# A change to a kernel

A Trainium2 kernel in Tile. Each change is traced through the code before it is run; then its result is given, and at the end why.

## The inputs

From the reference program:

~~~python
D_MODEL = 1024
BATCH = 1
SEQ = 256
DEPTH = 2
GRID_W = 64
CTX_LEN = 256
EPS = 1e-6
ROPE_THETA = 10000.0
Q_BLOCK = 128
LRU_WIDTH = 512
LRU_BLOCKS = 8
LRU_BLOCK = LRU_WIDTH // LRU_BLOCKS
CONV_W = 4
LRU_C = 8.0
MLA_HEADS = 8
MLA_Q_RANK = 256
MLA_KV_RANK = 128
MLA_NOPE = 64
MLA_ROPE = 32
MLA_V = 64
MLA_SCALE = (MLA_NOPE + MLA_ROPE) ** -0.5
GQA_HEADS = 8
GQA_KV_HEADS = 2
GQA_GROUP = GQA_HEADS // GQA_KV_HEADS
GQA_DIM = 64
GQA_SCALE = GQA_DIM ** -0.5
N_BRANCH = 3
BRANCH_W = 512
N_GROUPS = 4
EXPERTS_PER_GROUP = 8
N_EXPERTS = N_GROUPS * EXPERTS_PER_GROUP
TOP_K = 2
D_EXPERT = 256
KV_SIZES = (LRU_WIDTH, MLA_KV_RANK, MLA_ROPE, GQA_KV_HEADS * GQA_DIM, GQA_KV_HEADS * GQA_DIM)
Q_SIZES = (LRU_WIDTH, MLA_Q_RANK, GQA_HEADS * GQA_DIM, N_BRANCH * D_MODEL)
KV_SIDE = LRU_WIDTH + MLA_KV_RANK + MLA_ROPE + 2 * GQA_KV_HEADS * GQA_DIM
D_IN = KV_SIDE + LRU_WIDTH + MLA_Q_RANK + GQA_HEADS * GQA_DIM + N_BRANCH * D_MODEL
~~~

The reference program's inputs, by name, type and shape:

~~~text
x: float32 [1, 256, 1024]
c: float32 [1, 1024]
ctx: float32 [1, 256, 1024]
c_ctx: float32 [1024]
w_mod: float32 [2, 1024, 6144]
b_mod: float32 [2, 6144]
g_mix: float32 [2, 1024]
g_ffn: float32 [2, 1024]
w_in: float32 [2, 1024, 5280]
conv_w: float32 [2, 4, 512]
conv_b: float32 [2, 512]
lru_wa: float32 [2, 2, 8, 64, 64]
lru_ba: float32 [2, 2, 512]
lru_wi: float32 [2, 2, 8, 64, 64]
lru_bi: float32 [2, 2, 512]
lru_lambda: float32 [2, 2, 512]
mla_gq: float32 [2, 256]
mla_wuq: float32 [2, 256, 768]
mla_gkv: float32 [2, 128]
mla_wukv: float32 [2, 128, 1024]
gqa_gq: float32 [2, 64]
gqa_gk: float32 [2, 64]
w_branch: float32 [2, 3, 512, 1024]
w_out: float32 [2, 1024, 1024]
moe_wg: float32 [2, 1024, 4]
moe_bg: float32 [2, 4]
moe_we: float32 [2, 1024, 32]
moe_be: float32 [2, 32]
moe_w1: float32 [2, 32, 1024, 256]
moe_w3: float32 [2, 32, 1024, 256]
moe_w2: float32 [2, 32, 256, 1024]
g_final: float32 [1024]
~~~

## The kernel

This version passes the check below. Parts that the changes do not touch are left out, as marked.

~~~python
import math
import numpy as np
import concourse.bass as bass
import concourse.tile as tile
from concourse import mybir
F32 = mybir.dt.float32
F32R = mybir.dt.float32r
BF16 = mybir.dt.bfloat16
I32 = mybir.dt.int32
AF = mybir.ActivationFunctionType
ALU = mybir.AluOpType
AX = mybir.AxisListType.X
PSUM = bass.MemoryType.PSUM
D, SEQ, CTX, DEPTH = 1024, 256, 256, 2
EPS = 1e-6
CAP = 64
NE = 32
W_BLOCKS = [(0, 256), (256, 256), (512, 160), (672, 256), (928, 256), (1184, 256),
            (1440, 256), (1696, 256), (1952, 256)] + [(2208 + 256 * i, 256) for i in range(12)]
W_OFF = {}
_o = 0
for _c, _n in W_BLOCKS:
    W_OFF[_c] = (_o, _n)
    _o += 8 * _n
CI, CPM, CPG, CON, COH, CTR, CRT, CIO, CSL = 0, 128, 256, 384, 416, 448, 576, 1600, 1856
NC = 1872 + 32
SGM, SGF, SCW, SCB, SBA, SBI, SLM, SGQ, SGKV, SHQ, SHK, SBM, SBR, SWR = (
    0, 8, 16, 32, 36, 44, 52, 60, 62, 63, 64, 65, 113, 114)
NS = 114 + 8 * 36
class Net:
    def __init__(self, tc, ap, dbg=None):
        self.tc, self.nc, self.ap, self.dbg = tc, tc.nc, ap, dbg or {}
        self.fallback, self.nw, self.na = True, 3, (17, 18)
        self.wcnt = self.nx = 0
        self.nb1 = 16
    def ps(self, tag, shape=(128, 512), dt=F32, name=None):
        return self.pp.tile(list(shape), dt, tag=tag, name=name or "ps_" + tag)
    def tiny(self, shape, dt=F32, name="ty"):
        return self.ty.tile(list(shape), dt, name=name)
    def tiny1(self, shape, dt=F32, name="ty"):
        return self.ty1.tile(list(shape), dt, name=name)
    def dump(self, name, ap):
        if name in self.dbg:
            self.nc.sync.dma_start(self.dbg[name], ap)
    def mark(self, name, ins):
        if hasattr(self, "marks"):
            self.marks.append((name, ins.ins.name))
    def dumpi(self, name, i, ap):
        if name in self.dbg:
            self.nc.sync.dma_start(self.dbg[name][:, i, :], ap)
    def wblock(self, src, shape):
        n = self.wcnt % (self.nw + self.nx)
        self.wcnt += 1
        if n < self.nw:
            t = self.wp.tile([128, 2048], F32, tag="w", name="wblk")
        else:
            t = self.mo.tile([128, 2048], F32, tag="wx", name="wblk", bufs=self.nx)
        n = int(np.prod(shape))
        v = t[:, :n]
        if len(shape) == 2:
            v = v.rearrange("p (a b) -> p a b", b=shape[1])
        elif len(shape) == 3:
            v = v.rearrange("p (a b c) -> p a b c", b=shape[1], c=shape[2])
        if src is not None:
            self.nc.sync.dma_start(v, src)
        return v
    def win(self, l, c):
        off, n = W_OFF[c]
        return self.wblock(self.ap["w_in"][l, :, off:off + 8 * n].rearrange("p (k c) -> p k c", c=n), (8, n))
    def rsqrt(self, out, ms, shape):
        v = self.nc.vector
        y, t = out, self.tiny(shape, name="nt")
        v.tensor_scalar(y.bitcast(I32), ms.bitcast(I32), -0.5, 1597463007.0, op0=ALU.mult, op1=ALU.add)
        for _ in range(3):
            v.tensor_tensor(t, y, y, op=ALU.mult)
            v.scalar_tensor_tensor(t, t, -0.5, ms, op0=ALU.mult, op1=ALU.mult)
            v.scalar_tensor_tensor(y, t, 1.5, y, op0=ALU.add, op1=ALU.mult)
    def bcast_rows(self, ps, cols):
        for t, c in enumerate(cols):
            self.nc.tensor.transpose(ps[:, 128 * t:128 * t + 128], c, self.ident)
    def stat(self, p, j, off, T):
        sq = self.sqp.tile([128, 512], F32, tag="sq", name="sq")
        self.nc.scalar.activation(sq[:, :T], self.xT[:, j, off:off + T], AF.Square)
        q = j % 4
        self.nc.tensor.matmul(p[32 * q:32 * q + 32, :T], self.ones32, sq[:, :T], start=j < 4, stop=j >= 4)
    def rows(self):
        return self.sqp.tile([128, 512], F32, tag="rows", name="rows")
    def rstd(self, p, T, rows=None):
        nc, TT = self.nc, T // 128
        if rows is None:
            rows = self.rows()
            nc.vector.tensor_copy(rows[:, :T], p[:, :T])
        pc = self.ps("t", (128, 4, 128))
        for t in range(TT):
            nc.tensor.transpose(pc[:, t, :], rows[:, 128 * t:128 * t + 128], self.ident)
        ss = self.tiny([128, TT], name="ss")
        nc.vector.reduce_sum(ss, pc[:, :TT, :].rearrange("p t (c r) -> p t c r", r=32)[:, :, :, 0], axis=AX)
        ms = self.tiny([128, TT], name="ms")
        nc.vector.tensor_scalar(ms, ss, 1.0 / D, EPS, op0=ALU.mult, op1=ALU.add)
        r = self.tiny([128, TT], name="rs")
        self.rsqrt(r, ms, [128, TT])
        return r
    def rstd_b(self, r, T):
        pb = self.ps("m")
        self.bcast_rows(pb, [r[:, t:t + 1].to_broadcast([128, 128]) for t in range(T // 128)])
        return pb
    def norm(self, pb, off, T, G, SH, j, out):
        nc = self.nc
        for s in range(T // 256):
            r = 1 - s if T == 512 else 0
            c = slice(256 * s, 256 * s + 256)
            nc.vector.scalar_tensor_tensor(out[:, c], self.xT[:, j, off:off + T][:, c], G[:, j, r:r + 1], pb[:, c],
                                           op0=ALU.mult, op1=ALU.mult)
            nc.scalar.activation(out[:, c], out[:, c], AF.Identity, bias=SH[:, j, r:r + 1])
    def norm_split(self, pb, G, SH, j, hi, lo):
        nc = self.nc
        t = self.sqp.tile([128, 512], F32, tag="sq", name="hf")
        for s in range(2):
            c, sh = slice(256 * s, 256 * s + 256), SH[:, j, 1 - s:2 - s]
            nc.vector.scalar_tensor_tensor(t[:, c], self.xT[:, j, c], G[:, j, 1 - s:2 - s], pb[:, c],
                                           op0=ALU.mult, op1=ALU.mult)
            if j % 2:
                nc.scalar.activation(hi[:, c], t[:, c], AF.Identity, bias=sh)
                nc.vector.scalar_tensor_tensor(lo[:, c], t[:, c], sh, hi[:, c].bitcast(F32),
                                               op0=ALU.add, op1=ALU.subtract)
            else:
                nc.scalar.activation(t[:, c], t[:, c], AF.Identity, bias=sh)
        if j % 2 == 0:
            self.split(t, hi, lo, nc.gpsimd)
    def split(self, src, hi, lo, eng=None):
        self.nc.scalar.activation(hi, src, AF.Copy)
        if eng is None:
            self.nc.vector.tensor_tensor(lo, src, hi.bitcast(F32), op=ALU.subtract)
        else:
            self.gtt(lo, src, hi.bitcast(F32), ALU.subtract)
    def gtt(self, out, a, b, op):
        self.nc.gpsimd.tensor_tensor(out, a, b, op=op)
    def gcopy(self, out, a):
        self.nc.gpsimd.tensor_scalar(out, a, 1.0, None, op0=ALU.mult)
    def wsplit(self, w, c0, nk, m=128, eng=None):
        parts = []
        for k0 in range(0, nk, 4):
            t = self.mx.tile([128, 2, 4, 128], F32R, tag="sp", name="spl")
            hi, lo = t[:, 0, :, :m], t[:, 1, :, :m]
            self.split(w[:, k0:k0 + 4, c0:c0 + m], hi, lo, eng)
            parts += [(hi[:, k], lo[:, k]) for k in range(4)]
        return parts
    def dense(self, p, w, x, cs, first=True, last=True, mark=None):
        nk = len(x)
        for k in range(nk):
            (hi, lo), (xh, xl) = w[k], x[k]
            i = self.nc.tensor.matmul(p, hi, xh[:, cs], start=first and k == 0, stop=False)
            if k == 0 and mark:
                self.mark(mark, i)
            self.nc.tensor.matmul(p, hi, xl[:, cs], start=False, stop=False)
            self.nc.tensor.matmul(p, lo, xh[:, cs], start=False, stop=last and k == nk - 1)
    def gr(self, tag, name, dt=F32, shape=(128, 512)):
        return self.mx.tile(list(shape), dt, tag=tag, name=name)
    def gl(self, tag, name, dt=F32):
        return self.mx.tile([128, self.Tq], dt, tag="b" if tag == "a" and self.Tq == 256 else tag, name=name)
    def mod_steps(self, l, b):
        st = {}
        def step(k):
            if k == 0:
                st["p"] = self.ps("d")
            p = st["p"]
            w = self.wblock(self.ap["w_mod"][l, 128 * k:128 * k + 128, 2048 * b:2048 * b + 2048], (2048,))
            for c in range(4):
                self.nc.tensor.matmul(p[32 * c:32 * c + 32, :], self.csil[:, k, :], w[:, 512 * c:512 * c + 512],
                                      start=k == 0, stop=k == 7)
            if k == 7:
                self.mod_end(l, b, p)
        return [lambda k=k: step(k) for k in range(8)]
    def mod_first(self, l):
        nc, st = self.nc, {}
        def step(h, k2):
# ... lines 177 to 182 left out
            elif place == "t":
                w = self.gr("lt", "wm", F32, (128, 4, 512)).rearrange("p (a b) c -> p a b c", b=2)
            else:
                w = None
            c0 = 512 * h
            if w is None:
                ws = [[self.gr("z", "wm") for _ in range(2)] for _ in range(2)]
                for i in range(2):
                    for k in range(2):
                        nc.sync.dma_start(ws[i][k], self.ap["w_mod"][l, 256 * k2 + 128 * k:256 * k2 + 128 * k + 128,
                                                                     1024 * i + c0:1024 * i + c0 + 512])
            else:
                ws = [[w[:, i, k] for k in range(2)] for i in range(2)]
                for i in range(2):
# ... lines 197 to 207 left out
            m = self.sqp.tile([128, 512], F32, tag="rows", name="mrow")
# ... lines 209 to 221 left out
    def mod_end(self, l, b, p):
        nc = self.nc
        m = self.sqp.tile([128, 512], F32, tag="rows", name="mrow")
# ... lines 225 to 236 left out
        elif b == 1:
            nc.vector.tensor_scalar(M[:, 16:24, :], M[:, 16:24, :], 0.5, None, op0=ALU.mult)
        else:
            self.gain(M[:, 32:40, :], sm[:, SGF:SGF + 8])
            self.router_cols(l)
    def router_cols(self, l):
        nc, v = self.nc, self.nc.vector
        M, sm = self.modT[l], self.small[l]
        wr = sm[:, SWR:SWR + 288].rearrange("p (k c) -> p k c", c=36)
        for r in range(2 if l == 0 else 1):
            v.tensor_tensor(self.wrg[l][:, r], wr, M[:, 32:40, r:r + 1].to_broadcast([128, 8, 36]), op=ALU.mult)
        p = self.ps("t")
# ... lines 249 to 256 left out
    def gain(self, sc, g):
        for r in range(2):
            self.nc.vector.scalar_tensor_tensor(sc[:, :, r], sc[:, :, r], 1.0, g, op0=ALU.add, op1=ALU.mult)
    def proj(self, tag, w, c0, m, cs, hT, mark=None, xs=None):
        p = self.ps(tag)
        self.dense(p[:m, cs], self.wsplit(w, c0, 8, m), hT, xs or cs, mark=mark)
        return p
    def mixer(self, l, pb):
        nc, tc = self.nc, self.tc
        v, s, g = nc.vector, nc.scalar, nc.gpsimd
        sm, M = self.small[l], self.modT[l]
        full = l == 0
        lo, Tq = (0, 512) if full else (256, 256)
        self.Tq = Tq
        L, A, Z = slice(lo, 512), slice(0, 512), slice(0, Tq)
        t0 = lo // 128
        ap = self.ap
        if full:
            first = self.mod_first(0)
            for st in first[:4]:
                st()
        w = [self.win(l, 0)]
        if full:
            for st in first[4:]:
                st()
        w.append(self.win(l, 256))
        def xsplit(kh, i):
            return self.wsplit(w[i // 2][:, 4 * kh:4 * kh + 4], 128 * (i % 2), 4)
        xw = [xsplit(0, i) for i in range(3)]
        hT = []
        for j in range(8):
            hi, lw = self.gr("h", "hTh", F32R), self.gr("h", "hTl", F32R)
            self.norm_split(pb, M[:, 8:16, :], M[:, 0:8, :], j, hi, lw)
            hT.append((hi, lw))
        mods = self.mod_steps(0, 1) + self.mod_steps(0, 2) if full else self.mod_steps(1, 2)
        def domods(n):
            for _ in range(min(n, len(mods))):
                mods.pop(0)()
        bd = []
        for i in range(4):
            t = self.mx.tile([128, 4, 128], F32, tag="z" if full else "a", name="bd")
            nc.sync.dma_start(t, ap["lru_bd"][l, :, 512 * i:512 * i + 512].rearrange("p (a b) -> p a b", b=128))
            bd.append(t)
        xc = []
        ps = [self.ps("acc"), self.ps("acc"), self.ps("s"), self.ps("s")]
        for kh in range(2):
            for i in range(4):
                ws = xw.pop(0) if xw else xsplit(kh, i)
                self.dense(ps[i], ws, hT[4 * kh:4 * kh + 4], A, first=kh == 0, last=kh == 1, mark=f"xr{i}.{kh}")
        if full:
            self.late_consts()
        for i in range(4):
            p = ps[i]
            pv = p.rearrange("p (a b) -> p a b", b=256)
            x = self.gr("y" if full else "a", "xc")
            xv = x.rearrange("p (a b) -> p a b", b=256)
            cw = [sm[:, SCW + 4 * i + j:SCW + 4 * i + j + 1] for j in range(4)]
            s.activation(xv, pv, AF.Identity, bias=sm[:, SCB + i:SCB + i + 1], scale=cw[2])
            for j, o, n in ((0, xv[:, :, 2:], pv[:, :, :254]), (1, xv[:, :, 1:], pv[:, :, :255]),
                            (3, xv[:, :, :255], pv[:, :, 1:])):
                v.scalar_tensor_tensor(o, n, cw[j], o, op0=ALU.mult, op1=ALU.add)
            xc.append(x)
            self.dumpi(f"xc{l}", i, x)
        wuq = self.mx.tile([128, 2, 768], F32, tag="wuq", name="wuq")
        nc.sync.dma_start(wuq, ap["mla_wuq"][l].rearrange("(k p) c -> p k c", p=128))
        wukv = self.mx.tile([128, 1024], F32, tag="wukv", name="wukv")
        nc.sync.dma_start(wukv, ap["mla_wukv"][l])
        sp = self.lru_sp[l]
        yr = []
        def lru(i2):
            A_, G_ = {}, {}
            T = self.gr("lt", "lt", F32, (128, 4, 512))
            ids = [(i, d) for i in (2 * i2, 2 * i2 + 1) for d in range(2)]
            for n, (i, d) in enumerate(ids):
                col = 4 * d + i
                pr = self.ps("s")
                nc.tensor.matmul(pr, bd[d][:, i], xc[i], start=True, stop=True)
                pi = self.ps("s")
                nc.tensor.matmul(pi, bd[2 + d][:, i], xc[i], start=True, stop=True)
                a, gg = self.gr("a", "la"), self.gr("a", "lg")
                c1 = slice(col, col + 1)
                t = T[:, n]
                s.activation(t, pr, AF.Tanh, bias=self.hba[l][:, c1], scale=0.5)
                s.activation(a, t, AF.Exp, bias=self.lru_sn[l][:, c1], scale=self.lru_sn[l][:, c1])
                s.activation(t, t, AF.Tanh, bias=sp[:, c1], scale=sp[:, c1])
                s.activation(gg, pi, AF.Tanh, bias=self.hbi[l][:, c1], scale=0.5)
                v.scalar_tensor_tensor(gg, gg, 1.0, xc[i], op0=ALU.add, op1=ALU.mult)
                A_[i, d], G_[i, d] = a, gg
            s.activation(T, T, AF.Sqrt, scale=0.25)
            for n, (i, d) in enumerate(ids):
                t, a, h = T[:, n], A_[i, d], G_[i, d]
                v.scalar_tensor_tensor(t, a, 1.0, t, op0=ALU.add, op1=ALU.mult)
                self.gtt(h, h, t, ALU.mult)
                if d == 0:
                    v.tensor_tensor_scan(h, a, h, 0.0, op0=ALU.mult, op1=ALU.add)
                else:
                    v.tensor_tensor_scan(h[:, 255::-1], a[:, 255::-1], h[:, 255::-1], 0.0,
                                         op0=ALU.mult, op1=ALU.add)
                    v.tensor_tensor_scan(h[:, :255:-1], a[:, :255:-1], h[:, :255:-1], h[:, 0:1],
                                         op0=ALU.mult, op1=ALU.add)
                    y = self.gl("a", "yr")
                    self.gtt(y, G_[i, 0][:, L], h[:, L], ALU.add)
                    yr.append(y)
        def sq_of(p, cs):
            q = self.sqp.tile([128, 512], F32, tag="sq", name="sqn")
            s.activation(q[:, cs], p[:, cs], AF.Square)
            return q
        def tok_major(rows, parts):
            pc = self.ps("t", (128, 4, 128))
            for t in range(4):
                n = parts(t)
                if n:
                    nc.tensor.transpose(pc[:, t, :n], rows[:n, 128 * t:128 * t + 128], self.ident[:n, :n])
            return pc
        def rope_in(x, n, perm, cs, sn, eng):
            pr = self.ps("m")
            nc.tensor.matmul(pr[:n, :256], perm[:n, :n], x[:n], start=True, stop=True)
            a = self.sqp.tile([128, 512], F32, tag="sq", name="ra")
            v.tensor_tensor(a[:n, :256], pr[:n, :256], sn[:n], op=ALU.mult)
            if eng is v:
                v.tensor_tensor(x[:n], x[:n], cs[:n], op=ALU.mult)
            else:
                self.gtt(x[:n], x[:n], cs[:n], ALU.mult)
            v.tensor_tensor(x[:n], x[:n], a[:n, :256], op=ALU.add)
        w = self.win(l, 512)
        p = self.proj("acc", w, 0, 128, A, hT, "ckv")
        ckv = self.gr("a", "ckv")
        q = sq_of(p, A)
        v.tensor_scalar(ckv, p, sm[:, SGKV:SGKV + 1], None, op0=ALU.mult)
        pa = self.ps("m")
        nc.tensor.matmul(pa[0:32, :], self.ones32, q, start=True, stop=True)
        rows = self.sqp.tile([128, 512], F32, tag="rows", name="rows")
        v.tensor_copy(rows[:32, :], pa[:32, :])
        lru(0)
        p = self.proj("acc", w, 128, 32, A, hT)
        kr = self.gr("a", "kr")
        v.tensor_copy(kr[:32], p[:32])
        domods(4)
        w = self.win(l, 1440)
        cq = [self.gl("a", "cq") for _ in range(2)]
        pa = self.ps("m")
        for i in range(2):
            p = self.proj("acc", w, 128 * i, 128, L, hT)
            q = sq_of(p, L)
            v.tensor_scalar(cq[i], p[:, L], self.gqs[l][:, i:i + 1], None, op0=ALU.mult)
            nc.tensor.matmul(pa[32:64, L], self.ones32, q[:, L], start=i == 0, stop=i == 1)
        v.tensor_copy(rows[32:64, L], pa[32:64, L])
        rope_in(kr[:, 256:], 32, self.permM, self.cosM, self.sinM, v)
        pc = tok_major(rows, lambda t: 64 if t >= t0 else 32)
        ms = self.tiny([128, 4, 2], name="mms")
        v.memset(ms, 1.0)
        v.tensor_scalar(ms[:, :, 0:1], pc[:, :, 0:1], 1.0 / 128, EPS, op0=ALU.mult, op1=ALU.add)
        v.tensor_scalar(ms[:, t0:, 1:2], pc[:, t0:, 32:33], 1.0 / 256, EPS, op0=ALU.mult, op1=ALU.add)
        mrs = self.tiny([128, 4, 2], name="mrs")
        self.rsqrt(mrs, ms, [128, 4, 2])
        pb = self.ps("m")
        self.bcast_rows(pb, [mrs[:, t, 0:1].to_broadcast([128, 128]) for t in range(4)])
        v.tensor_tensor(ckv, ckv, pb, op=ALU.mult)
        self.dump(f"ckv{l}", ckv)
        domods(4)
        gel = []
        def gates(i2):
            w = self.win(l, 928 + 256 * i2)
            for i in (2 * i2, 2 * i2 + 1):
                p = self.proj("acc", w, 128 * (i % 2), 128, L, hT)
                a, x = self.gl("z", "ga"), self.gl("gt", "gx")
                s.activation(x, p[:, L], AF.Copy)
                s.activation(a, p[:, L], AF.Square)
                g.tensor_scalar(a, a, 0.044715, 1.0, op0=ALU.mult, op1=ALU.add)
                self.gtt(a, a, x, ALU.mult)
                s.activation(a, a, AF.Tanh, scale=0.7978845608028654)
                v.scalar_tensor_tensor(a, a, 1.0, x, op0=ALU.add, op1=ALU.mult)
                gel.append(a)
        gates(0)
        lru(1)
        domods(4)
        gates(1)
        domods(4)
        y0 = []
        for i in range(4):
            f = self.gl("gt", "y0")
            v.scalar_tensor_tensor(f, gel[i], 0.5, yr[i], op0=ALU.mult, op1=ALU.mult)
            self.dumpi(f"yr{l}", i, f)
            hi, lw = self.gl("y", "yh", F32R), self.gl("y", "yl", F32R)
            self.split(f, hi, lw)
            y0.append((hi, lw))
        zT = [None] * 8
        zs = [None] * 8
        st = {}
        def merge(b, j, y):
            if j % 2 == 0:
                st["m"] = self.win(l, 2208 + 1024 * b + 128 * j)
            if j % 4 == 0:
                st["b"] = self.wblock(ap["w_branch"][l, b, :, 512 * (j // 4):512 * (j // 4) + 512]
                                      .rearrange("(k p) c -> p k c", p=128), (4, 512))
            pm = self.proj("acc", st["m"], 128 * (j % 2), 128, L, hT, f"mg{b}.{j}")
            gt = self.gl("gt", "gt")
            s.activation(gt, pm[:, L], AF.Tanh, scale=0.5)
            pp = self.ps("acc")
            self.dense(pp[:, L], self.wsplit(st["b"], 128 * (j % 4), 4), y, Z)
            if b == 0:
                zT[j] = self.gl("z", "zT")
                v.scalar_tensor_tensor(zT[j], gt, 1.0, pp[:, L], op0=ALU.add, op1=ALU.mult)
                return
            v.scalar_tensor_tensor(gt, gt, 1.0, pp[:, L], op0=ALU.add, op1=ALU.mult)
            self.gtt(zT[j], zT[j], gt, ALU.add)
            if b == 2:
                hi, lw = self.gl("a", "zh", F32R), self.gl("a", "zl", F32R)
                self.split(zT[j], hi, lw)
                zs[j] = (hi, lw)
        def softmax(pS, n, rs):
            nb = self.tiny([128, 1], name="nb")
            v.reduce_max(nb, pS[:, :n], axis=AX, negate=True)
            v.tensor_tensor(nb, nb, rs, op=ALU.mult)
            P = self.gr("a", "P")
            sm_ = self.tiny([128, 1], name="sm")
            s.activation(P[:, :n], pS[:, :n], AF.Exp, bias=nb, scale=rs, accum_out=sm_)
            r = self.tiny([128, 1], name="r")
            v.reciprocal(r, sm_)
            v.tensor_scalar(P[:, :n], P[:, :n], r, None, op0=ALU.mult)
            return P
        def attend(kT, qT, vcols, po, rs):
            for st in range(t0 // 2, 2):
                nk = 256 * (st + 1)
                Ps = [[], []]
                for hh in range(2):
                    for qt in range(2):
                        pS = self.ps("s")
                        a = 256 * st + 128 * qt - lo
                        nc.tensor.matmul(pS[:, :nk], qT[hh][:, a:a + 128], kT[hh][:, :nk], start=True, stop=True)
                        Ps[hh].append(softmax(pS, nk, rs(2 * st + qt, hh)))
                for c2 in range(nk // 256):
                    PT = []
                    for hh in range(2):
                        pt = self.ps("t", (128, 2, 256))
                        for cc in range(2):
                            for qt in range(2):
                                c = 2 * c2 + cc
                                nc.tensor.transpose(pt[:, cc, 128 * qt:128 * qt + 128],
                                                    Ps[hh][qt][:, 128 * c:128 * c + 128], self.ident)
                        t_ = self.gr("a", "PT", F32, (128, 2, 256))
                        s.activation(t_, pt, AF.Copy)
                        PT.append(t_)
                    for cc in range(2):
                        c = 2 * c2 + cc
                        for hh in range(2):
                            nc.tensor.matmul(po[64 * hh:64 * hh + 64, 256 * st:256 * st + 256], vcols(c, hh),
                                             PT[hh][:, cc, :], start=c == 0, stop=c == nk // 128 - 1)
        def y_split(ys):
            out = []
            for i in range(4):
                hi, lw = self.gl("y", "yh", F32R), self.gl("y", "yl", F32R)
                self.split(ys[:, i], hi, lw)
                out.append((hi, lw))
            return out
        steps = [(0, j) for j in range(8)]
        def fill(y, n, nm):
            for _ in range(n):
                b, j = steps.pop(0)
                merge(b, j, y)
                domods(nm)
        if full:
            mods += self.mod_steps(1, 0)
        y1 = self.gr("lt", "y1", F32, (128, 4, Tq))
        for i in range(4):
            if i % 2 == 0:
                p = self.ps("m")
                for k in range(2):
                    nc.tensor.matmul(p[:, L], wuq[:, k, 512 + 64 * i:640 + 64 * i], cq[k], start=k == 0, stop=k == 1)
                qr = self.gl("a", "qr")
                v.tensor_copy(qr, p[:, L])
                rope_in(qr[:, Tq - 256:], 128, self.permM, self.cosM, self.sinM, g)
            V = self.gr("a", "V", F32, (128, 4, 128))
            p = self.ps("m", (128, 4, 128))
            for t in range(4):
                nc.tensor.matmul(p[:, t, :], ckv[:, 128 * t:128 * t + 128], wukv[:, 512 + 128 * i:640 + 128 * i],
                                 start=True, stop=True)
            s.activation(V, p, AF.Copy)
            QT = [self.gl("a", "QT") for _ in range(2)]
            KT = [self.gr("a", "KT") for _ in range(2)]
# ... lines 537 to 543 left out
            p2 = self.ps("m")
            nc.tensor.matmul(p2, wukv[:, 128 * i:128 * i + 128], ckv, start=True, stop=True)
            for hh in range(2):
                v.tensor_copy(KT[hh][0:64, :], p2[64 * hh:64 * hh + 64, :])
# ... lines 548 to 559 left out
        pa = self.ps("m")
        nc.tensor.matmul(pa[0:32, :], self.onesh, q, start=True, stop=True)
        rows = self.sqp.tile([128, 512], F32, tag="rows", name="rows")
        v.tensor_copy(rows[:32, :], pa[:32, :])
# ... lines 564 to 573 left out
        for t in range(4):
            for hh in range(2):
                nc.tensor.matmul(pb[64 * hh:64 * hh + 64, 128 * t:128 * t + 128],
                                 krs[:, t, hh:hh + 1].to_broadcast([128, 64]), self.ident, start=True, stop=True)
        gks = self.gr("a", "gks")
        for hh in range(2):
# ... lines 580 to 584 left out
        for i in range(4):
# ... lines 586 to 590 left out
            s.activation(x, p[:, L], AF.Identity, scale=self.gqs[l][:, 2:3])
            nc.tensor.matmul(pa[32 * i:32 * i + 32, L], self.onesh, q[:, L], start=True, stop=True)
            gq.append(x)
        rows = self.sqp.tile([128, 512], F32, tag="rows", name="rows")
        v.tensor_copy(rows[:, L], pa[:, L])
        pc = tok_major(rows, lambda t: 128 if t >= t0 else 0)
        ms = self.tiny([128, 4, 8], name="qms")
        v.tensor_scalar(ms[:, t0:].rearrange("p t (c r) -> p t c r", r=2),
# ... lines 599 to 611 left out
        for i in range(4):
            po = self.ps("o")
            kv = i // 2
            attend([(gk if kv == hh else gks)[64 * hh:64 * hh + 64] for hh in range(2)],
                   [gq[i][64 * hh:64 * hh + 64] for hh in range(2)],
                   lambda c, hh: gv[:, c, 64 * kv:64 * kv + 64], po, lambda t, hh: qrs[:, t, 2 * i + hh:2 * i + hh + 1])
# ... lines 618 to 621 left out
        fill(y2, 8, 1)
        domods(99)
        T2 = 512 if l == 0 else 256
        x2 = 512 - T2
        pst, prt = self.ps("m"), self.ps("o")
        def tail(j):
            self.stat(pst, j, x2, T2)
            for r in range(T2 // 256):
                nc.tensor.matmul(prt[:36, 256 * r:256 * r + 256], self.wrg[l][:, 1 - r if T2 == 512 else 0, j, :],
                                 self.xT[:, j, x2 + 256 * r:x2 + 256 * r + 256], start=j + r == 0, stop=j == 7,
                                 skip_group_check=True)
        for j in range(8):
            if j % 2 == 0:
# ... lines 635 to 642 left out
    def residual(self, j, p, plo, T, xlo, G):
        for s in range(T // 256):
            x = self.xT[:, j, xlo + 256 * s:xlo + 256 * s + 256]
            r = 1 if xlo + 256 * s < 256 else 0
            self.nc.vector.scalar_tensor_tensor(x, p[:, plo + 256 * s:plo + 256 * s + 256], G[:, j, r:r + 1], x,
                                                op0=ALU.mult, op1=ALU.add)
    def route(self, l, p, rs, T):
        nc = self.nc
        v, s, g = nc.vector, nc.scalar, nc.gpsimd
        TT = T // 128
        lt = self.sqp.tile([128, 512], F32, tag="rows", name="lgT")
# ... lines 654 to 658 left out
        for t in range(TT):
            r = (1 if t < 2 else 0) if T == 512 else 0
            v.scalar_tensor_tensor(Lg[:, t, :], pt[:, t, :36], rs[:, t:t + 1], self.rrow[l][:, r, :],
                                   op0=ALU.mult, op1=ALU.add)
        gl, el = Lg[:, :, 0:4], Lg[:, :, 4:36]
        def b(x, n):
            return x[:, :, None].to_broadcast([128, TT, n])
        def io(n):
            return self.iota[:, None, :n].to_broadcast([128, TT, n])
        def first(eq, n, nm):
            cand = self.tiny1([128, TT, n], name=nm + "c")
            v.scalar_tensor_tensor(cand, eq, -64.0, io(n), op0=ALU.mult, op1=ALU.add)
            i = self.tiny1([128, TT], name=nm + "i")
            v.tensor_reduce(i, cand, axis=AX, op=ALU.min)
            oh = self.tiny1([128, TT, n], name=nm + "o")
            v.tensor_tensor(oh, cand, b(i, n), op=ALU.is_equal)
            return i, oh
# ... lines 676 to 706 left out
        kp = self.mo.tile([128, 4, TT], F32, tag="kp", name="kp")
# ... lines 708 to 714 left out
        ek = self.mo.tile([128, 2, TT], F32, tag="ek", name="ek")
# ... lines 716 to 724 left out
        for t in range(TT):
            for u in range(t + 1):
                nc.tensor.matmul(pr[:, t, :], self.tri if u == t else self.onesb, Mb[:, u, :], start=u == 0, stop=u == t)
        for t in range(TT):
            nc.tensor.matmul(pr[:, TT, :], self.onesb, Mb[:, t, :], start=t == 0, stop=t == TT - 1)
        rk = self.mo.tile([128, 2, TT], F32, tag="rk", name="rk")
# ... lines 731 to 736 left out
        mci = self.mo.tile([128, 1], I32, tag="mci", name="mci")
        v.tensor_scalar(mci, mc, -0.498, None, op0=ALU.add)
        return kp, ek, rk, mci
    def keys(self, kp, ek, rk, T):
# ... lines 741 to 749 left out
        kr = self.mo.tile([128, 4, T], F32, tag="krow", name="krow")
# ... lines 751 to 755 left out
    def experts(self, l, T, xlo, hh, kp, krow):
        nc = self.nc
        v, s, g = nc.vector, nc.scalar, nc.gpsimd
        TT = T // 128
        GF = self.modT[l][:, 40:48, :]
        ap = self.ap
        XG, W, H, CB, OB = {}, {}, {}, {}, {}
        def load(P):
            def blk(n, e, k):
                return self.wblock(ap[n][l, e].rearrange("(p k) f -> p k f", k=k), (k, 2048 // k))
            es = (2 * P, 2 * P + 1)
            W[P] = [[blk(n, e, k) for e in es] for n, k in (("moe_w1", 8), ("moe_w3", 8), ("moe_w2", 2))]
        def gather(q):
            kq = self.tiny([128, 2, TT], name="kq")
            v.tensor_scalar(kq, kp[:, 0:2, :], float(-256 * q), None, op0=ALU.add)
            G = self.mo.tile([128, TT, 256], F32R, tag="G", name="G", bufs=1)
# ... lines 772 to 775 left out
            xg = self.mo.tile([128, 8, 256], F32, tag="xg", name="xg", bufs=2)
            for j2 in range(4):
                p = self.ps("acc", (128, 2, 256))
# ... lines 779 to 788 left out
        def combiner(P):
            sid = self.sid[:, P:P + 1]
            Cp = self.mo.tile([128, T], F32R, tag="C", name="C", bufs=4)
# ... lines 792 to 795 left out
            for k in range(2):
                junk = self.sqp.tile([128, 512], F32, tag="sq", name="junk")
# ... lines 798 to 802 left out
        def up(P):
# ... lines 804 to 814 left out
            th = self.mo.tile([128, 256], F32, tag="th", name="th", bufs=2)
            s.activation(th, ph[:, 0, :], AF.Tanh, scale=0.5)
            v.scalar_tensor_tensor(th, th, 1.0, ph[:, 0, :], op0=ALU.add, op1=ALU.mult)
            he = self.mo.tile([128, 256], F32, tag="he", name="he", bufs=2)
            v.scalar_tensor_tensor(he, th, CB[P][1], ph[:, 1, :], op0=ALU.mult, op1=ALU.mult)
            H[P] = he
        def down(P):
# ... lines 822 to 826 left out
            hT = self.mo.tile([128, 2, 128], F32, tag="heT", name="heT", bufs=2)
            v.tensor_copy(hT, pt)
            ob = [self.mo.tile([128, 1024], F32R, tag="ob", name="ob", bufs=6) for _ in range(2)]
            for half in range(2):
                po = self.ps("o" if half == 0 else "m")
                for k in range(2):
                    for i in range(2):
# ... lines 834 to 838 left out
        def combine(Ps, tail=None):
            o, c = [OB.pop(P) for P in Ps], [CB.pop(P) for P in Ps]
            m = 2 * len(Ps)
            for j in range(8):
                p = self.ps("acc")
                for n in range(m):
                    nc.tensor.matmul(p[:, :T], o[n // 2][n % 2][:, 128 * j:128 * j + 128], c[n // 2][0][:, :T],
                                     start=n == 0, stop=n == m - 1)
                self.residual(j, p, 0, T, xlo, GF)
                if tail:
                    tail(j)
# ... lines 850 to 871 left out
    def moe_end(self, l):
# ... lines 873 to 878 left out
        def tail(j):
            for t in range(2):
                nc.tensor.transpose(ps[t][j // 4][:, 128 * (j % 4):128 * (j % 4) + 128],
                                    self.xT[:, j, 256 + 128 * t:384 + 128 * t], self.ident)
        def end():
            ss = self.tiny([128, 2, 2], name="fss")
            for t in range(2):
                for h in range(2):
                    sq = self.sqp.tile([128, 512], F32, tag="sq", name="fsq")
# ... lines 888 to 893 left out
            for t in range(2):
                ot = self.mo.tile([128, 1024], F32, tag="ob", name="ot", bufs=6)
# ... lines 896 to 901 left out
    def moe(self, l, pst, prt):
        nc, tc = self.nc, self.tc
        v, s = nc.vector, nc.scalar
        T = 512 if l == 0 else 256
        xlo = 512 - T
        TT = T // 128
        M = self.modT[l]
        if l == DEPTH - 1:
            self.grow = self.mo.tile([128, D], F32, tag="grow", name="grow")
            nc.scalar.dma_start(self.grow, self.ap["gfin"].to_broadcast([128, D]))
        rs = self.rstd(pst, T)
        kp, ek, rk, mci = self.route(l, prt, rs, T)
        pb = self.rstd_b(rs, T)
        if l == 0:
            for m in self.mod_steps(1, 1):
                m()
        hh = [self.mo.tile([128, TT, 8, 128], F32R, tag=f"hh{i}", name=f"hh{i}") for i in range(2)]
        for j4 in range(2):
            hb = [self.mo.tile([128, 2, 512], F32, tag="ob", name="hT2", bufs=6) for _ in range(2)]
            hT = [hb[j // 2][:, j % 2, :T] for j in range(4)]
            for j in range(4):
                self.norm(pb, xlo, T, M[:, 32:40, :], M[:, 24:32, :], 4 * j4 + j, hT[j])
            for t in range(TT):
                p = self.ps("acc", (128, 4, 16, 8))
                for jj in range(4):
                    nc.tensor.transpose(p[:, jj], hT[jj][:, 128 * t:128 * t + 128], self.ident)
                hi, lw = [h[:, t, :, 64 * j4:64 * j4 + 64] for h in hh]
                p = p.rearrange("p j a k -> p k (j a)")
                s.activation(hi, p, AF.Copy)
                f = self.sqp.tile([128, 8, 64], F32, tag="sq", name="hraw")
                s.activation(f, p, AF.Copy)
                self.gtt(lw, f, hi.bitcast(F32), ALU.subtract)
        krow = self.keys(kp, ek, rk, T)
        if l < DEPTH - 1:
            self.nrow = self.rows()
        self.experts(l, T, xlo, hh, kp, krow)
        if self.fallback:
            n = nc.values_load(mci[0:1, 0:1], min_val=0, max_val=8)
            with tc.If(n > 1):
                with tc.For_i(1, n, 1):
                    v.tensor_scalar(rk, rk, float(-CAP), None, op0=ALU.add)
                    krow2 = self.keys(kp, ek, rk, T)
                    self.experts(l, T, xlo, hh, kp, krow2)
    def build(self):
        nc, tc, ap = self.nc, self.tc, self.ap
        v, s, g = nc.vector, nc.scalar, nc.gpsimd
        import contextlib
        es = contextlib.ExitStack()
        with es:
            cp = es.enter_context(tc.tile_pool(name="cp", bufs=1))
            self.ty = es.enter_context(tc.tile_pool(name="ty", bufs=2))
            self.ty1 = es.enter_context(tc.tile_pool(name="ty1", bufs=1))
            sqp = es.enter_context(tc.tile_pool(name="sqp", bufs=1)).tile
            self.sqp = type("SQ", (), {"tile": staticmethod(
                lambda sh, dt, tag, name: sqp(sh, dt, tag=tag, name=name, bufs={"sq": 3, "rows": 1}[tag]))})
            self.wp = es.enter_context(tc.tile_pool(name="wp", bufs=self.nw))
            self.pp = es.enter_context(tc.tile_pool(name="pp", bufs=1, space=PSUM))
            _t = self.pp.tile
            nb = {"acc": 2, "s": 2, "t": 1, "o": 1, "m": 1, "d": 1}
            self.pp = type("PP", (), {"tile": staticmethod(lambda sh, dt, tag, name: _t(sh, dt, tag=tag, name=name, bufs=nb[tag]))})
            cin = cp.tile([128, 16], F32, name="cin")
            nc.scalar.dma_start(cin, ap["cvec"])
            self.cp = cp
            self.cst = cst = cp.tile([128, NC], F32, name="cst")
            nc.scalar.dma_start(cst[:, :CTR], ap["consts"][:, :CTR])
            self.small = [cp.tile([128, NS], F32, name=f"small{l}") for l in range(DEPTH)]
            nc.scalar.dma_start(self.small[0], ap["small"][0])
            self.ident = cst[:, CI:CI + 128]
            self.permM = cst[:, CPM:CPM + 128]
            self.permG = cst[:, CPG:CPG + 128]
            self.ones32 = cst[:, CON:CON + 32]
            self.onesh = cst[:, COH:COH + 32]
            self.cosM, self.sinM, self.cosG, self.sinG = [cst[:, CRT + 256 * i:CRT + 256 * i + 256] for i in range(4)]
            self.iota = cst[:, CIO:CIO + 256]
            self.sid = cst[:, CSL:CSL + 16]
            th = cp.tile([128, 16], F32, name="cth")
            s.activation(th, cin[:, 0:16], AF.Tanh, scale=0.5)
            v.scalar_tensor_tensor(th, th, 1.0, cin[:, 0:16], op0=ALU.add, op1=ALU.mult)
            self.csil = cp.tile([128, 8, 32], F32, name="csil")
            v.tensor_scalar(self.csil[:, :, 0], th[:, 0:8], 0.5, None, op0=ALU.mult)
            v.tensor_scalar(self.csil[:, :, 1:], th[:, 8:16][:, :, None].to_broadcast([128, 8, 31]), 0.5, None,
                            op0=ALU.mult)
            self.modT = [cp.tile([128, 48, 2], F32, name=f"modT{l}") for l in range(DEPTH)]
            self.wrg = [cp.tile([128, 2 - l, 8, 36], F32, name=f"wrg{l}") for l in range(DEPTH)]
            self.rrow = [cp.tile([128, 2, 36], F32, name=f"rrow{l}") for l in range(DEPTH)]
            self.xT = cp.tile([128, 8, 512], F32, name="xT")
            for l in range(DEPTH):
                with tc.tile_pool(name="mx", bufs=1) as mx:
                    mt = mx.tile
                    nbm = {"h": 16, "y": 8, "z": 8, "a": self.na[l], "b": self.nb1, "lt": 1, "gt": 2, "sp": 3,
                           "wuq": 1, "wukv": 1}
                    self.mx = type("MX", (), {"tile": staticmethod(
                        lambda sh, dt, tag, name, bufs=None: mt(sh, dt, tag=tag, name=name, bufs=nbm[tag]))})
                    if l == 0:
                        pb = self.load_x()
                    else:
                        pb = self.rstd_b(self.rstd(None, 512, self.nrow), 512)
                    pst, prt = self.mixer(l, pb)
                self.dump(f"xm{l}", self.xT)
                with tc.tile_pool(name="mo", bufs=1) as mo:
                    self.mo = mo
                    self.wcnt, self.nx = 0, (4, 7)[l]
                    self.moe(l, pst, prt)
                self.wcnt = self.nx = 0
                self.dump(f"xe{l}", self.xT)
    def load_x(self):
        nc, ap = self.nc, self.ap
        src = [ap["ctx"][0, 0:128], ap["ctx"][0, 128:256], ap["x"][0, 0:128], ap["x"][0, 128:256]]
        pst = self.ps("m")
        xs = []
        for h in range(2):
            for t in range(4):
                x = self.gr("y", "xs")
                nc.sync.dma_start(x, src[t][:, 512 * h:512 * h + 512])
                xs.append(x)
        for j in range(8):
            p = self.ps("acc", (128, 4, 128))
            for t in range(4):
                nc.tensor.transpose(p[:, t, :], xs[4 * (j // 4) + t][:, 128 * (j % 4):128 * (j % 4) + 128], self.ident)
            (nc.vector.tensor_copy if j % 2 else nc.scalar.copy)(self.xT[:, j, :].rearrange("p (t q) -> p t q", q=128), p)
        for j in range(8):
            self.stat(pst, j, 0, 512)
        return self.rstd_b(self.rstd(pst, 512), 512)
    def late_consts(self):
        nc, ap, cp, cst = self.nc, self.ap, self.cp, self.cst
        v = nc.vector
        nc.sync.dma_start(cst[:, CTR:], ap["consts"][:, CTR:])
        nc.sync.dma_start(self.small[1], ap["small"][1])
        self.tri = cp.tile([128, 128], BF16, name="tri")
        v.tensor_copy(self.tri, cst[:, CTR:CTR + 128])
        self.onesb = cp.tile([128, 128], BF16, name="onesb")
        v.memset(self.onesb, 1.0)
        self.lru_sp, self.lru_sn, self.hba, self.hbi, self.gqs = [], [], [], [], []
        for l in range(DEPTH):
            self.prep_cols(cp, l)
    def prep_cols(self, cp, l):
        nc = self.nc
        v, s = nc.vector, nc.scalar
        sm = self.small[l]
        lam = sm[:, SLM:SLM + 8]
        a = cp.tile([128, 8], F32, name=f"la{l}")
        v.tensor_scalar(a, lam, -1.0, None, op0=ALU.mult)
        v.tensor_tensor(a, a, lam, op=ALU.min)
        e = cp.tile([128, 8], F32, name=f"le{l}")
        s.activation(e, a, AF.Exp)
        d = cp.tile([128, 8], F32, name=f"ld{l}")
        v.tensor_scalar(d, e, 2.0, None, op0=ALU.add)
        v.reciprocal(d, d)
        v.tensor_tensor(e, e, d, op=ALU.mult)
        v.tensor_tensor(d, e, e, op=ALU.mult)
        acc = cp.tile([128, 8], F32, name=f"lc{l}")
        n = 8
        v.tensor_scalar(acc, d, 1.0 / (2 * n + 1), 1.0 / (2 * n - 1), op0=ALU.mult, op1=ALU.add)
        for i in range(n - 2, -1, -1):
            v.tensor_tensor(acc, acc, d, op=ALU.mult)
            v.tensor_scalar(acc, acc, 1.0 / (2 * i + 1), None, op0=ALU.add)
        v.tensor_tensor(acc, acc, e, op=ALU.mult)
        m = cp.tile([128, 8], F32, name=f"lm{l}")
        v.tensor_scalar(m, lam, -1.0, 0.0, op0=ALU.mult, op1=ALU.max)
        v.scalar_tensor_tensor(acc, acc, 2.0, m, op0=ALU.mult, op1=ALU.add)
        sp = cp.tile([128, 8], F32, name=f"lsp{l}")
        v.tensor_scalar(sp, acc, 2.0, None, op0=ALU.mult)
        self.lru_sp.append(sp)
        sn = cp.tile([128, 8], F32, name=f"lsn{l}")
        v.tensor_scalar(sn, acc, -4.0, None, op0=ALU.mult)
        self.lru_sn.append(sn)
        hb = cp.tile([128, 16], F32, name=f"hb{l}")
        v.tensor_scalar(hb, sm[:, SBA:SBA + 16], 0.5, None, op0=ALU.mult)
        self.hba.append(hb[:, 0:8])
        self.hbi.append(hb[:, 8:16])
        gq = cp.tile([128, 3], F32, name=f"gqs{l}")
        v.tensor_scalar(gq[:, 0:2], sm[:, SGQ:SGQ + 2], 96 ** -0.5, None, op0=ALU.mult)
        v.tensor_scalar(gq[:, 2:3], sm[:, SHQ:SHQ + 1], 0.125, None, op0=ALU.mult)
        self.gqs.append(gq)
def _rope(n, rot):
    f32 = np.float32
    rows = n // 64
    row = np.repeat(np.arange(rows), 64).astype(f32)
    col = np.tile(np.arange(64), rows).astype(f32)
    q = rot // 4
    fr = (f32(10000.0) ** (-np.arange(q, dtype=f32) / f32(q))).astype(f32)
    ang = np.concatenate([row[:, None] * fr, col[:, None] * fr], -1)
    return np.cos(ang).astype(f32), np.sin(ang).astype(f32)
def _consts():
    c = np.zeros((128, NC), np.float32)
    p = np.arange(128)
    c[p, CI + p] = 1.0
    for base, rot in ((CPM, 32), (CPG, 64)):
        h = rot // 2
        for m in range(128):
            r = m % rot
            k = m + h if r < h else m - h
            c[k, base + m] = -1.0 if r < h else 1.0
    c[:, CON:CON + 32] = 1.0
    c[:64, COH] = 1.0
    c[64:, COH + 1] = 1.0
    c[:, CTR:CTR + 128] = (p[:, None] < p[None, :])
# ... lines 1099 to 1106 left out
def _cols(a):
    a = np.asarray(a)
    return a.reshape(-1, 128).T
def prepare(I):
    I = {k: np.asarray(a) for k, a in I.items()}
# ... lines 1112 to 1160 left out
def kernel(**inputs):
    import concourse.bacc as _bacc
    from concourse.bass_utils import run_bass_kernel_spmd as _run
    ins = prepare(inputs)
    nc = _bacc.Bacc("TRN2", target_bir_lowering=False, num_devices=1)
    ap = {k: nc.dram_tensor(k, a.shape, mybir.dt.from_np(a.dtype), kind="ExternalInput").ap() for k, a in ins.items()}
    ap["out"] = nc.dram_tensor("out_0_dram", (1, SEQ, D), F32, kind="ExternalOutput").ap()
    with tile.TileContext(nc) as tc:
        net = Net(tc, ap)
        net.build()
    r = _run(nc, [ins], core_ids=[0])
    return r.results[0]["out_0_dram"]
~~~

## The check

Each version is built for the chip and then run in the instruction-level simulator with its race detector on. The run must end, and the outputs must be finite and agree with the reference within bounds. A version can fail by a data race, a semaphore race, a deadlock, NaN or inf, wrong values, a read of memory that it has not written, or a refusal by the build. The simulator fills memory that was never written with NaN and refuses most reads of bytes that still belong to an earlier tile. Tile gives a tile its slot at its first write; tiles of one tag take their slots in the order in which the code first writes them, while other ready work may be reordered; a deadlock over slots is found when the kernel is built. The race detector takes semaphore waits and drains, with what follows from them, as order. Queue order serves between TensorE's matmuls and transposes, except in the row-tile case below; on another engine it does not order a compute instruction's write after an earlier compute instruction's read, whatever the distance. It also counts as data races, when nothing orders them, two engines on one PSUM bank and 32-partition quadrant, reads included; two matmuls from different row tiles of one tiling mode into one bank and quadrant; and two Pool instructions in which different Q7 cores both read or both write the same 16 partitions, the cores being counted from each operand's start partition. A wait on an engine's compute instruction covers its earlier compute instructions. Most reads of SBUF or PSUM bytes last written under another tensor's name are refused, padding included.

## Change 1, to the kernel above

~~~diff
--- before.py
+++ after.py
@@ -30,7 +30,7 @@
 class Net:
     def __init__(self, tc, ap, dbg=None):
         self.tc, self.nc, self.ap, self.dbg = tc, tc.nc, ap, dbg or {}
-        self.fallback, self.nw, self.na = True, 3, (17, 18)
+        self.fallback, self.nw, self.na = True, 4, (15, 16)
         self.wcnt = self.nx = 0
         self.nb1 = 16
     def ps(self, tag, shape=(128, 512), dt=F32, name=None):
@@ -1000,7 +1000,7 @@
                 self.dump(f"xm{l}", self.xT)
                 with tc.tile_pool(name="mo", bufs=1) as mo:
                     self.mo = mo
-                    self.wcnt, self.nx = 0, (4, 7)[l]
+                    self.wcnt, self.nx = 0, (3, 6)[l]
                     self.moe(l, pst, prt)
                 self.wcnt = self.nx = 0
                 self.dump(f"xe{l}", self.xT)
~~~

### Trace

1. Hunk 1 sets `self.nw` from 3 to 4 and `self.na` from (17, 18) to (15, 16). It touches pool `wp` (tag "w", 8 KiB slots), the rotation in `wblock`, and mixer tag "a" (2 KiB slots). Hunk 2 sets `self.nx` from (4, 7) to (3, 6), which touches MoE tag "wx". No shape, PSUM bank or instruction changes.

2. Rotation in MoE: `n = self.wcnt % (self.nw + self.nx)`. Layer 0 had 3+4 = 7 and now has 4+3 = 7. Layer 1 had 3+7 = 10 and now has 4+6 = 10. With n = 0..3 on "w" and the rest on "wx", each tag still rotates in code order, and the total bytes match. In the mixer nx = 0, so n is always below 4 and only `wp` is used. This closes.

3. Does the mixer fit? Layer 0 `mx` in KiB: h 32, y 16, z 16, a 30, lt 8, gt 4, sp 12, wuq 6, wukv 4 = 128. Layer 1: h 32, y 8, z 8, a 32, b 16, lt 8, gt 2, sp 12, wuq 6, wukv 4 = 128. Add `wp` 32 and `sqp` 8 for 168. Visible `cp` is about 34,320 bytes, or 33.5 KiB (xT 16,384, cst 7,616, small 3,216, wrg 3,456 and the rest small), giving about 201.5 KiB. The Trainium skill's SBUF page gives about 208 KiB usable. That leaves about 6.5 KiB for `ty` and `ty1`, whose tiles in `route` are partly left out, so the exact total cannot be formed. The mixer grows by 4 KiB, and this stays a lesser risk.

4. Tag "a" in layer 1, 16 slots: bd 4, xc 4, ckv 1 make 9. `lru(0)` writes la and lg for four ids before `s.activation(T, T, AF.Sqrt...)`, which makes 17. The 17th is lg of id n = 3. By then `xc[0]` has had its last read in `v.scalar_tensor_tensor(gg, gg, 1.0, xc[i]...)` at n = 1, so its slot is free and 16 suffice. In `lru(1)`: bd 4, xc 2, ckv, kr and 8 give 16. yr and cq go to tag "b".

5. Layer 0, 15 slots: bd uses "z" and xc uses "y". In `lru(1)`, live are ckv, two yr, kr, two cq and 8 lru tiles = 14. The first new yr makes 15. Its inputs are finished before the second, so that one gets a slot.

6. Layer 0 MLA attention: ckv, kr, cq 2, qr, V, QT 2, KT 2 = 10, and four P make 14. At st = 0, PT[0] is the 15th. PT[1] follows the last transposes of `Ps[0]`, since nk = 256 has only c2 = 0, so a slot returns. At st = 1, P is read in both c2 trips, but QT and KT end with the scores and free four slots. No stall here. GQA shows gks, gq 4, gk, gv, P 4 and PT 2, about 13.

7. Do the merged results fit? `fill(y2, 8, 1)` runs `merge(2, j, y2)` for j = 0..7, and each trip has `hi, lw = self.gl("a", "zh", F32R), self.gl("a", "zl", F32R)`, kept by `zs[j] = (hi, lw)`. With Tq = 512, `gl` leaves the tag as "a". Trip 0 holds 2 slots, trip 3 holds 8, trip 6 holds 14. Trip 7 writes zh as the 15th and needs a 16th for zl. The old count was 17. In layer 1 these 16 tiles go to "b", whose `nb1 = 16` fits exactly.

8. Can an earlier pair be released before zl of j = 7? Printed code reads `zs` nowhere between the merges. Its consumer lies in the left-out lines 635 to 642 inside `for j in range(8)` after the fill. The kept list and the `proj`/`dense` form point to an output projection contracting all eight pairs for each output j. Then `zs[0]` is read last by output 7, while output 0 cannot close its accumulation without `zs[7]`. The two "acc" banks cannot hold eight open outputs. The 16th tile waits for a release that waits for the 16th tile. Ready work moved ahead cannot break that cycle.

9. Weighing: the weight rotation and the lru and attention peaks hold. The only rivals are the 4 KiB growth, whose total is not formable, and the unseen consumer. The strongest fault is the layer 0 need for 16 simultaneous "a" tiles against 15 slots, forecast to be reported as a slot deadlock when the kernel is built.

Verdict before the run: it deadlocks (chance of passing: 4 in 100).

### Result

The version deadlocked.

~~~text
DeadlockException: Deadlock detected!
Tile zl_4253 (needed by I-4255, InstTensorTensor from kernel.py::133) is waiting for a slot of tag 'a' of pool 'mx' (bufs=15); all of that tag's slots are held by zh_3859, zh_3914, zh_3971, zh_4026, zh_4085, zh_4140, zh_4197, zh_4252, zl_3860, zl_3915, zl_3972, zl_4027, zl_4086, zl_4141, zl_4198.
Tile spl_4337 (needed by I-4338, InstActivation from kernel.py::131) is waiting for a slot of tag 'sp' of pool 'mx' (bufs=3); all of that tag's slots are held by spl_4264, spl_4297, spl_4334.
Tile ps_acc_4333 (needed by I-4340, InstMatmult from kernel.py::152) is waiting for a slot of tag 'acc' of pool 'pp' (bufs=2); all of that tag's slots are held by ps_acc_4260, ps_acc_4293.
Tile wblk_4904 (needed by I-4905, InstDMACopy from kernel.py::65) is waiting for a slot of tag 'w' of pool 'wp' (bufs=4); all of that tag's slots are held by wblk_4331, wblk_4409, wblk_4487, wblk_4745.
If the tiles on a line above must be live at the same time, raise bufs= for their tag or give some of them another tag.
  line 1168, in kernel: with tile.TileContext(nc) as tc:
~~~

## Trying a fix

Steps 7 and 8 found this fault: `zl_4253` is the 16th tile kept by `zs`, and the `bufs=15` of tag 'a' hold eight `zh` and seven `zl`. The setting 15 in `self.na` set it off. Tag "z" has slots there that finished `zT` tiles give back.

~~~diff
--- before.py
+++ after.py
@@ -462,5 +462,5 @@
             self.gtt(zT[j], zT[j], gt, ALU.add)
             if b == 2:
-                hi, lw = self.gl("a", "zh", F32R), self.gl("a", "zl", F32R)
+                hi, lw = self.gl("a", "zh", F32R), self.gl("z" if j > 3 else "a", "zl", F32R)
                 self.split(zT[j], hi, lw)
                 zs[j] = (hi, lw)
~~~

Twelve kept tiles stay in "a" and four `zl` go to "z". When `zl` of j = 4 is first written, `zT[0]` to `zT[3]` have had their last printed reads in `split`, so no cycle arises. Layer 1 has eight "z" slots of the same width too. SBUF use stays as the change made it; the 4 KiB growth of the mixer and a left-out later use of "z" or `zT` are the remaining risks, both judged small. Chance of passing: 88 in 100.

The patched version passed the check.

The patched version passes, so the deadlock is gone and the 4 KiB larger mixer fits beside the left-out tiles. The patched version was not run on a chip. The patch cures the fault and keeps the whole change, with 15 slots on "a". It gives up slack on "z", since the last four `zl` now wait for slots that `zT` tiles leave.

## Why change 1 failed

Deciding rule: the tiles of one tag that must be live at the same time may not outnumber its `bufs`. It comes from the message, and the 16 from the code. Before the change, 17 slots for layer 0 in `self.na` covered them with one to spare; layer 1 puts these tiles on tag "b", where `self.nb1 = 16` holds them.

On a chip. The build stops while the instructions are being ordered, so no program exists and nothing reaches a chip.

The trace in hindsight. The forecast was right, and step 7 decided it with its count of 14 slots after trip 6 and a 16th needed for `zl`. Step 8 inferred the consumer from left-out lines; the held tiles confirm that none of the pairs was released, though the consumer itself stays unseen. The patched version settles the space doubt of step 3: it keeps the mixer of the change, with 128 KiB of `mx` in both layers and four "w" buffers, and it builds and passes.

To carry over. When a change trades slots of one tag for buffers of another, count the tiles that must be live at once, among them those that a list keeps until a later loop reads them all, per layer and by the tag actually chosen, and compare that count with the new `bufs`.
